# A change to a kernel

A Trainium2 kernel in Tile. Each change is traced through the code before it is run; then its result is given, and at the end why.

## The inputs

From the reference program:

~~~python
D_MODEL = 2048
BATCH = 1
SEQ = 256
DEPTH = 1
DEC_BATCH = 1
DEC_SEQ = 32
PAST_LEN = 128
CHUNK = 64
Q_BLOCK = 128
N_MEM = 256
EPS = 1e-6
NEG_INF = -1e30
GLA_HEADS = 4
GLA_DK = 128
GLA_DV = 256
GLA_GATE_RANK = 16
GLA_GATE_NORM = 16.0
DIFF_HEADS = 4
DIFF_DH = 64
DIFF_DV = 128
MEM_HEADS = 4
MEM_DH = 128
REL_BUCKETS = 32
REL_MAX_DIST = 128
D_FF = 5504
GLA_QK = GLA_HEADS * GLA_DK
GLA_V = GLA_HEADS * GLA_DV
DIFF_QK = DIFF_HEADS * 2 * DIFF_DH
DIFF_V = DIFF_HEADS * DIFF_DV
MEM_W = MEM_HEADS * MEM_DH
MIX_WIDTH = GLA_V + DIFF_V + MEM_W
SPLITS = (GLA_QK, GLA_QK, GLA_V, GLA_V, GLA_GATE_RANK, DIFF_QK, DIFF_QK, DIFF_V, MEM_W)
IN_WIDTH = GLA_QK * 2 + GLA_V * 2 + GLA_GATE_RANK + DIFF_QK * 2 + DIFF_V + MEM_W
kernel_name = 'hybrid_gla_diffattn_memory_macaron_step'
_first_inputs = setup_inputs
_narrow_inputs = setup_inputs
~~~

The reference program's inputs, by name, type and shape:

~~~text
x_prompt: float32 [1, 256, 2048]
x_sample: float32 [1, 32, 2048]
mem_prompt: float32 [1, 256, 2048]
cache_diff_k: float32 [1, 1, 128, 4, 128]
cache_diff_v: float32 [1, 1, 128, 4, 128]
state_gla: float32 [1, 1, 4, 128, 256]
cache_mem_k: float32 [1, 1, 256, 4, 128]
cache_mem_v: float32 [1, 1, 256, 4, 128]
rel_bias_table: float32 [32, 4]
norm_ffn1: float32 [1, 2048]
w_ffn1_in: float32 [1, 2048, 11008]
w_ffn1_out: float32 [1, 5504, 2048]
norm_mix: float32 [1, 2048]
w_in: float32 [1, 2048, 5136]
w_gla_g2: float32 [1, 16, 512]
b_gla_g: float32 [1, 512]
gla_out_norm: float32 [1, 256]
diff_q_norm: float32 [1, 64]
diff_k_norm: float32 [1, 64]
diff_lambda: float32 [1, 4, 64]
diff_out_norm: float32 [1, 128]
mem_norm: float32 [1, 2048]
w_mem_kv: float32 [1, 2048, 1024]
mem_q_norm: float32 [1, 128]
mem_k_norm: float32 [1, 128]
w_o: float32 [1, 2048, 2048]
norm_ffn2: float32 [1, 2048]
w_ffn2_in: float32 [1, 2048, 11008]
w_ffn2_out: float32 [1, 5504, 2048]
norm_final: float32 [1, 2048]
~~~

## The kernel

This version passes the check below. Parts that the changes do not touch are left out, as marked.

~~~python
import math
from collections import deque
from contextlib import ExitStack
import concourse.bass as bass
import concourse.tile as tile
from concourse import mybir
from concourse.masks import make_identity
from concourse._compat import with_exitstack
F32 = mybir.dt.float32
F32R = mybir.dt.float32r
I32 = mybir.dt.int32
AF = mybir.ActivationFunctionType
ALU = mybir.AluOpType
AX = mybir.AxisListType
PSUM = bass.MemoryType.PSUM
DRAM = bass.MemoryType.DRAM
P = 128
NT = 288
D = 2048
KB = 16
NF = 43
EPS = 1e-6
NEG = -1e30
LAM0 = 0.8 - 0.6 * math.exp(-0.0)
TT = ((0, 128), (128, 128), (256, 32))
ACT_SET = "natural_log_exp_and_others"
C_GQ, C_GK, C_GV, C_GR, C_GLR, C_DQ, C_DK, C_DV, C_MQ = 0, 512, 1024, 2048, 3072, 3088, 3600, 4112, 4624
G_MEM, G_F1, G_MQ, G_MIX, G_F2, G_FIN, G_BG, G_GO, G_DO, G_DQ, G_N = 0, 16, 32, 33, 49, 65, 81, 85, 87, 88, 89
AHEAD = 3
# ... lines 30 to 38 left out
):
    nc = tc.nc
    pe, dve, act, sp = nc.tensor, nc.vector, nc.scalar, nc.sync
    def pool(name, bufs=1, **kw):
        return ctx.enter_context(tc.tile_pool(name=name, bufs=bufs, **kw))
    const = pool("const")
    wsp = pool("wsp", 3)
    wrp = pool("wrp", 4)
    c4p = pool("c4p", 6)
    sqp = pool("sqp", 2)
# ... lines 49 to 51 left out
    ps2 = pool("ps2", 1, space=PSUM)
    dram = pool("dram", 1, space=DRAM)
    def c4(name):
        return c4p.tile([P, 1024], F32, tag="c4", name=name)
    def s1(name):
        return ps1.tile([P, 512], F32, tag="s1", name=name)
    def s2(name):
        return ps2.tile([P, 2, 512], F32, tag="s2", name=name)
    def sm(name):
        return smp.tile([P, 32], F32, tag="sm", name=name)
    def sq2(name):
        return sqp.tile([P, 2, NT], F32, tag="sq", name=name)
    def mm(out, lhsT, rhs, start=True, stop=True):
        pe.matmul(out, lhsT, rhs, start=start, stop=stop)
    def tr(out, in_):
        k = in_.shape[0]
        pe.transpose(out, in_, ident[:k, :k])
    def tt(out, a, b, op):
        dve.tensor_tensor(out, a, b, op=op)
    def mul(out, a, b):
        dve.tensor_tensor(out, a, b, op=ALU.mult)
    def ts(out, a, s):
        dve.tensor_scalar(out, a, s, None, op0=ALU.mult)
    def stt(out, a, s, b, op0, op1):
        dve.scalar_tensor_tensor(out, a, s, b, op0=op0, op1=op1)
    def split(hi, lo, src):
        act.copy(hi, src)
        tt(lo, src, hi.bitcast(F32), ALU.subtract)
    def gscale(out, src, g):
        act.activation(out, src, AF.Copy, scale=g)
    def gsplit(hi, lo, src, g):
        gscale(hi, src, g)
        stt(lo, src, g, hi.bitcast(F32), ALU.mult, ALU.subtract)
    def exp_tables():
        act.preload_act_table_set(ACT_SET)
    chunks = []
    def add_group(w, r0, nks, cols, nc_):
        for nk in nks:
            chunks.append((w, r0, nk, cols, nc_))
            r0 += nk * P
    HALVES = ((0, 22), (22, 43))
    def kparts(n):
        return [4] * (n // 4) + ([n % 4] if n % 4 else [])
    def add_ffn(wi, wo):
        F = NF * P
# ... lines 97 to 108 left out
    MIX = [(k, c, g) for k, c, n in (("dq", C_DQ, 2), ("dk", C_DK, 2), ("mq", C_MQ, 2), ("dv", C_DV, 2),
# ... lines 110 to 125 left out
    def load_chunk(i):
        w, r0, nk, cols, nc_ = chunks[i]
        t = wsp.tile([P, 1024], F32, tag="ws", name=f"ws{i}")
        n = nc_ * len(cols)
        v = t[:, :nk * n].rearrange("p (k c) -> p k c", c=n)
        for j, c0 in enumerate(cols):
            sp.dma_start(v[:, :, j * nc_:(j + 1) * nc_],
                         w[r0:r0 + nk * P, c0:c0 + nc_].rearrange("(k p) c -> p k c", p=P))
        staged[i] = t
    def split_chunk(i):
        w, r0, nk, cols, nc_ = chunks[i]
        n = nc_ * len(cols)
        t = staged.pop(i)
        wh = wrp.tile([P, 1024], F32R, tag="wh", name=f"wh{i}")
        wl = wrp.tile([P, 1024], F32R, tag="wl", name=f"wl{i}")
        split(wh[:, :n * nk], wl[:, :n * nk], t[:, :n * nk])
        halved[i] = tuple(a[:, :nk * n].rearrange("p (k c) -> p k c", c=n) for a in (wh, wl))
    def loads_to(i):
        while nxt[0] <= min(i, len(chunks) - 1):
            load_chunk(nxt[0])
            nxt[0] += 1
    def splits_to(i):
        while nxt[1] <= min(i, len(chunks) - 1):
            split_chunk(nxt[1])
            nxt[1] += 1
    def consume():
        i = nxt[2]
        nxt[2] += 1
        a = AHEAD if i >= 6 else 2
        splits_to(i + a)
        loads_to(i + a + 3)
        return chunks[i][2], halved.pop(i)
    class Thread:
        def __init__(self, lag):
            self.q, self.lag, self.ready = deque(), lag, 0
        def add(self, fn, mark=None, lag=None, delay=1, after=None):
            if not self.q:
                self.ready = max(self.ready, nxt[2] + delay)
            self.q.append((fn, mark, self.lag if lag is None else lag, after))
        def can(self):
            return self.q and self.ready <= nxt[2] and (self.q[0][3] is None or self.q[0][3] in done)
        def step(self):
            fn, mark, lag, after = self.q.popleft()
            if after:
                need(after)
            fn()
            self.ready = nxt[2] + lag
            if mark:
                done.add(mark)
        def pipe(self, steps, n, mark=None, lags=None):
            rounds = n + max(age for st in steps for _, age in st)
            for r in range(rounds):
                for k, st in enumerate(steps):
                    todo = [(fn, r - age) for fn, age in st if 0 <= r - age < n]
                    if todo:
                        self.add(lambda todo=todo: [fn(i) for fn, i in todo], lag=lags[k] if lags else None)
            if mark:
                self.add(lambda: None, mark)
    done = set()
    t_main, t_mem, t_diff, t_gla = threads = [Thread(1), Thread(2), Thread(2), Thread(2)]
    def side(most=2):
        for t in threads:
            if most and t.can():
                t.step()
                most -= 1
    def need(mark):
        while mark not in done:
            t = next(t for t in threads if any(x[1] == mark for x in t.q))
            t.step()
    def gemm(nchunk, xs, nblk=2):
        ps = psm.tile([P, 2, 512], F32, tag="m", name=f"m{nxt[2]}")
        k = 0
        for ci in range(nchunk):
            nk, (wh, wl) = consume()
            for part in range(2):
                for b in range(nblk):
                    cs = slice(b * P, (b + 1) * P)
                    o = ps[:, b, :NT]
                    for j in range(nk):
                        xh, xl = xs(k + j)
                        if part == 0:
                            mm(o, wh[:, j, cs], xh, ci == 0 and j == 0, False)
                            mm(o, wh[:, j, cs], xl, False, False)
                        else:
                            mm(o, wl[:, j, cs], xh, False, ci == nchunk - 1 and j == nk - 1)
            k += nk
            if ci < nchunk - 1:
                side()
        return ps
    fstack = [None]
    def open_ffn():
        st = ExitStack()
        fstack[0] = (st, st.enter_context(tc.tile_pool(name=f"h{nxt[2]}", bufs=1)),
                     st.enter_context(tc.tile_pool(name=f"ft{nxt[2]}", bufs=1)))
    def close_ffn():
        fstack[0][0].close()
    open_ffn()
    ft = fstack[0][2]
    gmem = ft.tile([16, P], F32, name="gmem")
    sp.dma_start(gmem, mem_norm.rearrange("o (r c) -> (o r) c", c=P))
    mems = {}
    def load_mem(j, parts=1):
        t = mems[j] = c4(f"mem{j}").rearrange("p (m c) -> p m c", c=512)
        src = mem_prompt[0, :, j * 512:(j + 1) * 512].rearrange("(m p) c -> p m c", p=P)
        n = 512 // parts
        for k in range(parts):
            cs = slice(k * n, (k + 1) * n)
            sp.dma_start(t[:, :, cs], src[:, :, cs])
            if parts > 1:
                loads_to(k)
    load_mem(0, 2)
    load_mem(1)
    loads_to(2)
    xtiles = {}
    def load_x(half, t):
        t0, n = TT[t]
        a = c4(f"x{half}{t}")
        src = x_prompt[0, t0:t0 + n] if t < 2 else x_sample[0]
        sp.dma_start(a[:n, :], src[:, half * 1024:(half + 1) * 1024])
        xtiles[half, t] = a
    garow = ft.tile([17, P], F32, name="garow")
    exp_tables()
    ident = const.tile([P, P], F32, name="ident")
    make_identity(nc, ident)
    ones = const.tile([P, P], F32, name="ones")
    dve.memset(ones, 1.0)
    x_res = const.tile([P, KB, NT], F32, name="x_res")
    uh = const.tile([P, KB, NT], F32R, name="uh")
    ul = const.tile([P, KB, NT], F32R, name="ul")
    acc = const.tile([P, 2, NT], F32, name="acc")
    G = const.tile([P, G_N], F32, name="G")
    dkc = const.tile([P, 4, P], F32, name="dkc")
    dvc = const.tile([P, 512], F32, name="dvc")
    Bx = const.tile([P, 4, 384], F32, name="Bx")
    Bs = const.tile([P, 160], F32, name="Bs")
    lam = const.tile([P, 1], F32, name="lam")
    mkn = ft.tile([P, P], F32, name="mkn")
    gdk = const.tile([P, 64], F32, name="gdk")
    mats = const.tile([P, 544], F32, name="mats")
    bones, tri, smask = mats[:, 0:128], mats[:, 128:256], mats[:, 256:544]
    bcols = bones.rearrange("p (b c) -> p b c", c=64)[:, :, 0]
    def gcol(i):
        return G[:, i:i + 1]
    def rsq(out, src, n, rows=P, scale=1.0):
        w = src.shape[1]
        v, r, t = (sm(f"rs{k}")[:rows, :w] for k in range(3))
        dve.tensor_scalar(v, src, 1.0 / n, EPS, op0=ALU.mult, op1=ALU.add)
        act.activation(r, v, AF.Ln)
        act.activation(r, r, AF.Exp, scale=-0.5)
        mul(t, v, r)
        stt(t, t, -0.5 * scale, r, ALU.mult, ALU.mult)
        stt(out, t, 1.5 * scale, r, ALU.add, ALU.mult)
    T3 = (0, 128, 160)
    def tok_sums(ps, blocks):
        for t, t0 in enumerate(T3):
            for j, b in enumerate(blocks):
                mm(ps[:, t:t + 1], b[:, t0:t0 + P], ones[:, 0:1], j == 0, j == len(blocks) - 1)
    def diags(r, d):
        d = d.rearrange("p (t c) -> p t c", c=P)
        for t in range(3):
            ts(d[:, t, :], ident, r[:, t:t + 1])
        return d
    def tok_spread(ps, diag):
        for t, t0 in enumerate(T3):
            mm(ps[:, t0:t0 + P], ones, diag[:, t, :])
    fresh = [True]
    def prep_sq(i):
        if fresh[0]:
            act.activation(acc, x_res[:, 2 * i:2 * i + 2, :], AF.Square)
            fresh[0] = False
        else:
            sq = sq2("sq")
            act.activation(sq, x_res[:, 2 * i:2 * i + 2, :], AF.Square)
            tt(acc, acc, sq, ALU.add)
    def prep_u(i, g0):
        for b in (2 * i, 2 * i + 1):
            gsplit(uh[:, b, :], ul[:, b, :], x_res[:, b, :], gcol(g0 + b))
    Rt = {}
    def later_R(name, tables=True):
        st = {}
        def a():
            if tables:
                exp_tables()
            ps = s1(f"ss_{name}")
            tok_sums(ps, [acc[:, 0, :], acc[:, 1, :]])
            st["r"] = sm(f"r_{name}")
            rsq(st["r"][:, 0:3], ps[:, 0:3], float(D))
            fresh[0] = True
            st["dg"] = diags(st["r"], sq2("dg").rearrange("p a c -> p (a c)")[:, :384])
        def b():
            ps = s1(f"sp_{name}")
            tok_spread(ps, st["dg"])
            R = const.tile([P, NT], F32, tag="R", name=f"R_{name}")
            act.copy(R, ps[:, :NT])
            Rt[0] = R
        t_main.add(a, lag=2)
        t_main.add(b, f"R_{name}")
    def Rb(n):
        return Rt[0].unsqueeze(1).to_broadcast([P, n, NT])
    hp = fstack[0][1]
    mTh = hp.tile([P, 22, NT], F32R, tag="hh", name="mTh").rearrange("p a t -> p (a t)")[:, :4096]
    mTl = hp.tile([P, 22, NT], F32R, tag="hl", name="mTl").rearrange("p a t -> p (a t)")[:, :4096]
    mTh = mTh.rearrange("p (k m) -> p k m", m=256)
    mTl = mTl.rearrange("p (k m) -> p k m", m=256)
    mss = sm("mss")
    mrs = sm("mrs")
    pt = s1("gT")
    tr(pt[:, :16], gmem)
    act.copy(G[:, :16], pt[:, :16])
    def mem_piece(i):
        j, q = divmod(i, 2)
        pv = s1(f"mt{i}").rearrange("p (k m) -> p k m", m=256)
        for k in range(2):
            for m in range(2):
                tr(pv[:, k, m * P:(m + 1) * P], mems[j][:, m, (2 * q + k) * P:(2 * q + k + 1) * P])
        for k in range(2):
            kb = 2 * i + k
            gsplit(mTh[:, kb, :], mTl[:, kb, :], pv[:, k, :], gcol(G_MEM + kb))
    def mem_squares(j):
        for m in range(2):
            act.activation(mems[j][:, m, :], mems[j][:, m, :], AF.Square, accum_out=mss[:, 4 * m + j:4 * m + j + 1])
    def gains_a():
        pt = s1("gT")
        tr(pt[:, :17], garow)
        act.copy(G[:, 16:33], pt[:, :17])
    def x_step(i):
        half, o = divmod(i, 4)
        ps = s2(f"xt{i}")
        for b in range(2):
            for t, (t0, n) in enumerate(TT):
                c = (2 * o + b) * P
                tr(ps[:, b, t0:t0 + n], xtiles[half, t][:n, c:c + P])
        act.copy(x_res[:, 2 * i:2 * i + 2, :], ps[:, :, :NT])
        prep_u(i, G_F1)
        prep_sq(i)
    mkT_p, mv_p = {}, {}
    def mem_group(g):
        ps = psm.tile([P, 2, 512], F32, tag="m", name=f"mm{g}")
        if g == 0:
            mem_piece(0)
            splits_to(0)
            loads_to(3)
            load_mem(2)
            mem_piece(1)
            splits_to(1)
            loads_to(4)
        for ci in range(8):
            nk, (wh, wl) = consume()
            for part in range(2):
                for m in range(2):
                    ms = slice(m * P, (m + 1) * P)
                    for j in range(nk):
                        k = 2 * ci + j
                        if part == 0:
                            mm(ps[:, m, :], mTh[:, k, ms], wh[:, j, :], k == 0, False)
                            mm(ps[:, m, :], mTl[:, k, ms], wh[:, j, :], False, False)
                        else:
                            mm(ps[:, m, :], mTh[:, k, ms], wl[:, j, :], False, k == 15)
            if g == 0:
                if ci < 6:
                    mem_piece(ci + 2)
                if ci % 2 == 0:
                    mem_squares(ci // 2)
                if ci == 0:
                    load_mem(3)
                for c, h, t in ((1, 0, 0), (2, 0, 1), (2, 0, 2), (3, 1, 0), (5, 1, 1), (6, 1, 2)):
                    if c == ci:
                        load_x(h, t)
                if ci == 3:
                    sp.dma_start(garow[0:16, :], norm_ffn1.rearrange("o (r c) -> (o r) c", c=P))
                    sp.dma_start(garow[16:17, :], mem_q_norm)
                if ci == 6:
                    t_main.add(gains_a)
                    for i in range(8):
                        t_main.add(lambda i=i: x_step(i), f"x{i}")
            if ci < 7:
                side()
        return ps
    def view(name):
        return c4(name).rearrange("p (m c) -> p m c", c=512)
    psk = mem_group(0)
    km = ft.tile([P, 2, 512], F32, tag="km", name="km")
    ks = sm("ks")
    km8 = km.rearrange("p m (h d) -> p (m h) d", d=P)
    def km_0():
        sp.dma_start(mkn, mem_k_norm.partition_broadcast(P))
        dve.reduce_sum(mrs[:, 0:2], mss[:, 0:8].rearrange("p (m j) -> p m j", j=4), axis=AX.X)
        rsq(mrs[:, 2:4], mrs[:, 0:2], float(D))
        for m in range(2):
            ts(km[:, m, :], psk[:, m, :], mrs[:, 2 + m:3 + m])
    def km_a():
        s = ft.tile([P, 2, 512], F32, tag="kq", name="kq")
        act.activation(s, km, AF.Square)
        dve.reduce_sum(ks[:, 0:8], s.rearrange("p m (h d) -> p (m h) d", d=P), axis=AX.X)
        rsq(ks[:, 8:16], ks[:, 0:8], 128.0)
    def km_b():
        for j in range(8):
            stt(km8[:, j, :], km8[:, j, :], ks[:, 8 + j:9 + j], mkn, ALU.mult, ALU.mult)
        sp.dma_start(mem_k_prompt[0, 0].rearrange("(m p) h d -> p m (h d)", p=P), km)
    def km_c():
        mkT_p[0] = c4("mkT_p").rearrange("p (h m) -> p h m", m=256)
        for g in range(2):
            pv = s1(f"mkt{g}").rearrange("p (h m) -> p h m", m=256)
            for h in range(2):
                for m in range(2):
                    tr(pv[:, h, m * P:(m + 1) * P], km8[:, 4 * m + 2 * g + h, :])
            gscale(mkT_p[0][:, 2 * g:2 * g + 2, :], pv, gcol(G_MQ))
    side()
    t_mem.add(km_0, delay=4)
    t_mem.add(km_a)
    psv = mem_group(1)
    mv_p = view("mv_p")
    def mv_0():
        for m in range(2):
            ts(mv_p[:, m, :], psv[:, m, :], mrs[:, 2 + m:3 + m])
    def mv_1():
        sp.dma_start(mem_v_prompt[0, 0].rearrange("(m p) h d -> p m (h d)", p=P), mv_p)
    need("x7")
    mv_0()
    for f in (km_b, km_c, mv_1):
        t_mem.add(f, delay=6)
    later_R("ffn1", tables=False)
    side()
    S = {}
    def lam_a():
        ld = S["ld"] = sq2("ld").rearrange("p a c -> p (a c)")[:, :256]
        sp.dma_start(ld, diff_lambda[0].rearrange("a d -> (a d)").unsqueeze(0).partition_broadcast(P))
        sp.dma_start(gdk, diff_k_norm.partition_broadcast(P))
        sp.dma_start(mats, c_mats[:, 128:672])
    def lam_b():
        l4 = S.pop("ld").rearrange("p (a b d) -> p a b d", a=2, b=2)
        pr = sq2("pr").rearrange("p a c -> p (a c)")[:, :128].rearrange("p (a d) -> p a d", d=64)
        mul(pr, l4[:, :, 0, :], l4[:, :, 1, :])
        lt = S["lt"] = sm("lt")
        dve.reduce_sum(lt[:, 0:2], pr, axis=AX.X)
        act.activation(lt[:, 2:4], lt[:, 0:2], AF.Exp)
        stt(lam, lt[:, 2:3], LAM0, lt[:, 3:4], ALU.add, ALU.subtract)
    def gains_b():
        a = S["grow"] = c4("grow")[:, :P]
        for r, n, src in ((G_MIX, 16, norm_mix), (G_F2, 16, norm_ffn2), (G_FIN, 16, norm_final), (G_BG, 4, b_gla_g),
                          (G_GO, 2, gla_out_norm), (G_DO, 1, diff_out_norm)):
            sp.dma_start(a[r - 33:r - 33 + n, :], src.rearrange("o (r c) -> (o r) c", c=P))
        for c in range(2):
            sp.dma_start(a[G_DQ - 33:G_DQ - 32, c * 64:(c + 1) * 64], diff_q_norm)
    def gains_c():
        pt = s1("gT")
        n = G_N - 33
        tr(pt[:, :n], S.pop("grow")[:n, :])
        act.copy(G[:, 33:], pt[:, :n])
        ts(gcol(G_DO), gcol(G_DO), 1.0 - LAM0)
    def mks_a():
        S["mks"] = view("mks")
        sp.dma_start(S["mks"], cache_mem_k[0, 0].rearrange("(m p) h d -> p m (h d)", p=P))
        S["mv_s"] = view("mv_s")
        sp.dma_start(S["mv_s"], cache_mem_v[0, 0].rearrange("(m p) h d -> p m (h d)", p=P))
    def mks_b(g):
        if g == 0:
            S["mkT_s"] = c4("mkT_s").rearrange("p (h m) -> p h m", m=256)
        pv = s1(f"mks{g}").rearrange("p (h m) -> p h m", m=256)
        for h in range(2):
            for m in range(2):
                tr(pv[:, h, m * P:(m + 1) * P], S["mks"][:, m, (2 * g + h) * P:(2 * g + h + 1) * P])
        gscale(S["mkT_s"][:, 2 * g:2 * g + 2, :], pv, gcol(G_MQ))
    def dks_a():
        S["dks"] = c4("dks")
        sp.dma_start(S["dks"][:, :512], cache_diff_k[0, 0].rearrange("p h d -> p (h d)"))
        sp.dma_start(dvc, cache_diff_v[0, 0].rearrange("p h d -> p (h d)"))
    def dks_b():
        pt_ = s1("dkst")
        for h in range(4):
            tr(pt_[:, h * P:(h + 1) * P], S["dks"][:, h * P:(h + 1) * P])
        gscale(dkc.rearrange("p h k -> p (h k)"), pt_, gcol(G_DQ))
    bias_d = dram.tile([4, 384], F32, name="bias_d")
    def bias_a():
        a = S["oh"] = c4("oh")
        sp.dma_start(a[:32, :384], c_onehot)
        sp.dma_start(a[:32, 384:388], rel_bias_table)
        sp.dma_start(a[:, 800:928], c_mats[:, 0:128])
    def bias_b():
        a = S["oh"]
        ps = s1("brow")
        mm(ps[:4, :384], a[:32, 384:388], a[:32, :384])
        act.copy(a[:4, 400:784], ps[:4, :384])
    def bias_c():
        sp.dma_start(bias_d, S["oh"][:4, 400:784])
    def bias_d_():
        a = S["hank"] = c4("hank").rearrange("p (h c) -> p h c", c=256)
        sp.dma_start(a, bass.AP(bias_d.tensor, bias_d.offset, [[1, P], [384, 4], [1, 256]]))
    def bias_e(g):
        pv = s1(f"bt{g}").rearrange("p (h c) -> p h c", c=256)
        for h in range(2):
            mm(pv[:, h, :], S["oh"][:, 800:928], S["hank"][:, 2 * g + h, :])
        act.copy(Bx[:, 2 * g:2 * g + 2, 128:384], pv)
    def bias_f():
        for h in range(4):
            sp.dma_start(Bs[32 * h:32 * h + 32, :], Bx[0:32, h, 128:288])
    def bias_g():
        dve.memset(Bx[0:64, :, 320:384], NEG)
        dve.tensor_copy(Bx[:, :, 0:128], Bx[:, :, 256:384])
    def wg2_a():
        S["wg2"] = c4("wg2")[:16, :512]
        sp.dma_start(S["wg2"], w_gla_g2[0])
    def s0_a():
        a = S["s0"] = c4("s0_s").rearrange("p (h e) -> p h e", e=256)
        sp.dma_start(a, state_gla[0, 0].rearrange("h d e -> d h e"))
    for f in (lam_a, lam_b, gains_b, gains_c, mks_a, lambda: mks_b(0), lambda: mks_b(1), dks_a, dks_b, bias_a, bias_b, bias_c, bias_d_,
              lambda: bias_e(0), lambda: bias_e(1), bias_f, bias_g):
        t_mem.add(f, lag=4)
    t_mem.add(wg2_a)
    t_mem.add(s0_a, "prep")
    def ffn(tag, mark, g_next, final=False):
        hp, fp = fstack[0][1], fstack[0][2]
        def ft(nm, bufs):
            return fp.tile([P, 2, NT], F32, tag=nm, bufs=bufs, name=f"{nm}_{tag}")
        def u(k):
            return uh[:, k, :], ul[:, k, :]
        for half, (a, b) in enumerate(HALVES):
            hh = hp.tile([P, 22, NT], F32R, tag="hh", name=f"hh{tag}{half}")
            hl = hp.tile([P, 22, NT], F32R, tag="hl", name=f"hl{tag}{half}")
            f = a
            while f < b:
# ... lines 547 to 565 left out
                if f == NF:
                    exp_tables()
                side()
            for g in range(8):
                ps = gemm(len(kparts(b - a)), lambda k: (hh[:, k, :], hl[:, k, :]))
                xs = x_res[:, 2 * g:2 * g + 2, :]
                if final and half == 1 and g == 7:
# ... lines 573 to 590 left out
    t4p = mstack.enter_context(tc.tile_pool(name="t4p", bufs=8))
    mxp = mstack.enter_context(tc.tile_pool(name="mxp", bufs=1))
    tlp = mstack.enter_context(tc.tile_pool(name="tlp", bufs=2))
    ttp = mstack.enter_context(tc.tile_pool(name="ttp", bufs=3))
    def t4(name, dt=F32):
        return t4p.tile([P, 4, NT], dt, tag="t4", name=name)
    def tL(name):
        return tlp.tile([P, 768], F32, tag="tL", name=name)
    def tT(name):
        return ttp.tile([P, 512], F32, tag="tT", name=name)
    cdh = mxp.tile([P, 8, NT], F32R, name="cdh")
    cdl = mxp.tile([P, 8, NT], F32R, name="cdl")
    aTs = [mxp.tile([P, NT], F32, name=f"aT{i}") for i in range(2)]
    for a in aTs:
        dve.memset(a, 0.0)
    dec = mxp.tile([P, 4, 5], F32, name="dec")
    junk = mxp.tile([P, P], F32, name="junk")
    glr = mxp.tile([16, NT], F32, name="glr")
    rsm = mxp.tile([P, 9], F32, name="rsm")
    rsd = mxp.tile([P, 18], F32, name="rsd")
    osum = mxp.tile([P, 18], F32, name="osum")
    M = {}
    MS = 128 ** -0.5
    def head_sums(thread, key, rhs, n, w, out, scale):
        st = {}
        def a(g):
            if g == 0:
                st["sq"] = {}
            sq = st["sq"][g] = sq2("hsq")
            act.activation(sq, M[key][:, 2 * g:2 * g + 2, :], AF.Square)
        def b():
            ps = s1(f"hs_{key}")
            for g in range(2):
                for j in range(2):
                    h = 2 * g + j
                    for t in range(2):
                        c = (t * 4 + h) * w
                        mm(ps[:, c:c + w], st["sq"][g][:, j, t * P:(t + 1) * P], rhs)
                    mm(ps[32 * h:32 * h + 32, 8 * w:9 * w], st["sq"][g][:, j, 256:288], rhs)
            rsq(out, ps[:, 0:9 * w], n, scale=scale)
        thread.add(lambda: (a(0), a(1)))
        thread.add(b)
    def mem_a(i):
        st = M["mem", i] = {}
        q = M["mq"]
        ps = s2("msc")
        if i < 4:
            for b in range(2):
                mm(ps[:, b, :256], q[:, i, b * P:(b + 1) * P], mkT_p[0][:, i, :])
            st["s"], st["rs"] = ps[:, :, :256], rsm[:, 0:8].rearrange("p (t h) -> p t h", h=4)[:, :, i]
        else:
            for h in range(4):
                mm(ps[32 * h:32 * h + 32, 0, :256], q[:, h, 256:288], S["mkT_s"][:, h, :])
            st["s"], st["rs"] = ps[:, 0:1, :256], rsm[:, 8:9]
    def mem_e(i):
        st = M["mem", i]
        sv, rs = st["s"], st["rs"]
        n = sv.shape[1]
        p = st["p"] = tT("mp")[:, :256 * n].rearrange("p (a m) -> p a m", m=256)
        m = st["m"] = sm("mx")
        dve.reduce_max(m[:, 0:n], sv, axis=AX.X)
        stt(m[:, 2:2 + n], m[:, 0:n], -1.0, rs, ALU.mult, ALU.mult)
        for q in range(n):
            act.activation(p[:, q, :], sv[:, q, :], AF.Exp, bias=m[:, 2 + q:3 + q], scale=rs[:, q:q + 1],
                           accum_out=m[:, 4 + q:5 + q])
    def mem_n(i):
        st = M["mem", i]
        m, p = st["m"], st["p"]
        n = p.shape[1]
        dve.reciprocal(m[:, 6:6 + n], m[:, 4:4 + n])
        for q in range(n):
            ts(p[:, q, :], p[:, q, :], m[:, 6 + q:7 + q])
    def mem_b(i):
        st = M["mem", i]
        n = 2 if i < 4 else 1
        pt_ = s1("mpT")[:, :256 * n]
        pv = pt_.rearrange("p (b q) -> p b q", b=2)
        for mb in range(2):
            for b in range(n):
                tr(pv[:, mb, b * P:(b + 1) * P], st["p"][:, b, mb * P:(mb + 1) * P])
        pT = tT("mpTs")[:, :256 * n]
        act.copy(pT, pt_)
        st["pT"] = pT.rearrange("p (b q) -> p b q", b=2)
    def mem_c(i):
        pT = M.pop(("mem", i))["pT"]
        ps = s1("mo")
# ... lines 677 to 686 left out
    DS = 64 ** -0.5
    def dk_a(t):
        t0, n = TT[t]
        st = M["dkt", t] = {}
        ps = st["ps"] = s1("dkt")
        for h in range(4):
            tr(ps[:n, h * P:(h + 1) * P], M["dk"][:, h, t0:t0 + n])
        sq = tT("dkq")
# ... lines 695 to 702 left out
    def dk_b(t):
        t0, n = TT[t]
        o = M.pop(("dkt", t))["o"]
        dst = diff_k_prompt[0, 0, t0:t0 + n] if t < 2 else diff_k_sample[0, 0]
        sp.dma_start(dst.rearrange("p h d -> p (h d)"), o[:n, :])
        pv = s1("dkb").rearrange("p (h k) -> p h k", k=P)
        for h in range(4):
            tr(pv[:, h, :n], o[:n, h * P:(h + 1) * P])
        gscale(M["dk"][:, :, t0:t0 + n], pv[:, :, :n], gcol(G_DQ))
    def dv_a(t):
        t0, n = TT[t]
        if t == 0:
            M["dvt"] = mxp.tile([P, 3, 512], F32, tag="tk", name="dvt")
        ps = s1("dvt")
        for h in range(4):
            tr(ps[:n, h * P:(h + 1) * P], M["dv"][:, h, t0:t0 + n])
        act.copy(M["dvt"][:n, t, :], ps[:n, :])
    def dv_out():
        sp.dma_start(diff_v_prompt[0, 0].rearrange("(t p) h d -> p t (h d)", p=P), M["dvt"][:, 0:2, :])
        sp.dma_start(diff_v_sample[0, 0].rearrange("p h d -> p (h d)"), M["dvt"][:32, 2, :])
    SEG_P, SEG_S = ((0, 128), (128, 384)), ((0, 160),)
    def diff_a(i):
        st = M["diff", i] = {}
        q, k = M["dq"], M["dk"]
        ps = st["s"] = s2("dsc")
# ... lines 728 to 737 left out
    def diff_s(i):
        st = M["diff", i]
        ps = st["s"]
        L = st["L"] = tL("dL")[:, :768 if i < 4 else 320].rearrange("p (c k) -> p c k", c=2)
# ... lines 742 to 752 left out
    def diff_e(i):
        st = M["diff", i]
        L, m, segs = st["L"], st["m"], SEG_P if i < 4 else SEG_S
        ns = len(segs)
        for j, (c0, c1) in enumerate(segs):
            for c in range(2):
                k = c * ns + j
                act.activation(L[:, c, c0:c1], L[:, c, c0:c1], AF.Exp, bias=m[:, 4 + k:5 + k],
                               accum_out=m[:, 8 + k:9 + k])
    def diff_n(i):
        st = M["diff", i]
        L, m, segs = st["L"], st["m"], SEG_P if i < 4 else SEG_S
        ns = len(segs)
        dve.reciprocal(m[:, 12:12 + 2 * ns], m[:, 8:8 + 2 * ns])
        ts(m[:, 12 + ns:12 + 2 * ns], m[:, 12 + ns:12 + 2 * ns], lam[:, 0:1])
        for j, (c0, c1) in enumerate(segs):
            ts(L[:, 1, c0:c1], L[:, 1, c0:c1], m[:, 12 + ns + j:13 + ns + j])
            stt(L[:, 0, c0:c1], L[:, 0, c0:c1], m[:, 12 + j:13 + j], L[:, 1, c0:c1], ALU.mult, ALU.subtract)
    def diff_b(i):
        st = M["diff", i]
# ... lines 773 to 788 left out
        ps = s1("do").rearrange("p (t d) -> p t d", d=P)
# ... lines 790 to 808 left out
    def od_a():
        od = M["od"]
        rsq(osum[:, 9:18], osum[:, 0:9], 128.0)
        mul(od, od, osum[:, 9:18].unsqueeze(2).to_broadcast([P, 9, P]))
    def od_b(g):
        od = M["od"]
        ps = s1("odt")
# ... lines 816 to 825 left out
    def gla_z(hp_):
        if hp_ == 0:
            M["GB"] = t4("GB")
        ps = s2("gz")
        for j in range(2):
            h = 2 * hp_ + j
            mm(ps[:, j, :NT], S["wg2"][:, h * P:(h + 1) * P], glr)
        for j in range(2):
            h = 2 * hp_ + j
            dve.tensor_scalar(M["GB"][:, h, :], ps[:, j, :NT], gcol(G_BG + h), None, op0=ALU.add)
    def gla_g1():
        s, gb = t4("S"), M["GB"]
        M["S"] = s
        act.activation(s, gb, AF.Abs)
        act.activation(s, s, AF.Exp, scale=-1.0)
    def gla_g2():
        s, gb = M["S"], M["GB"]
        act.activation(s, s, AF.Ln, bias=1.0)
        stt(gb, gb, 0.0, s, ALU.min, ALU.subtract)
    def gla_g3():
        s, gb = M["S"], M["GB"]
        for h in range(4):
            dve.tensor_tensor_scan(s[:, h, :], smask, gb[:, h, :], 0.0, op0=ALU.mult, op1=ALU.add)
        act.activation(gb, s, AF.Exp, scale=1.0 / 16.0)
    def gla_g4():
        gb = M["GB"]
        dve.tensor_copy(dec[:, :, 0:4], gb[:, :, 0:256].rearrange("p h (c t) -> p h c t", t=64)[:, :, :, 63])
        dve.tensor_copy(dec[:, :, 4:5], gb[:, :, 287:288])
    def gla_k1(g):
        s = M["S"][:, 2 * g:2 * g + 2, :]
        e = M["E3", g] = sq2("E3")
        for h in range(2):
            b = s[:, h, 0:256].rearrange("p (c t) -> p c t", t=64)
            tt(e[:, h, 0:256].rearrange("p (c t) -> p c t", t=64),
               b[:, :, 63:64].to_broadcast([P, 4, 64]), b, ALU.subtract)
        tt(e[:, :, 256:288], s[:, :, 287:288].to_broadcast([P, 2, 32]), s[:, :, 256:288], ALU.subtract)
        act.activation(e, e, AF.Exp, scale=1.0 / 16.0)
        act.activation(s, s, AF.Exp, scale=-1.0 / 16.0)
    def gla_k2(g):
        s, k = M["S"][:, 2 * g:2 * g + 2, :], M["gk"][:, 2 * g:2 * g + 2, :]
        mul(s, s, k)
        mul(k, k, M.pop(("E3", g)))
    def gla_kdt(t):
        t0, n = TT[t]
        if t == 0:
            M["kdt"] = mxp.tile([P, 3, 512], F32, tag="tk", name="kdt")
        ps = s1("kdt")
        for h in range(4):
            tr(ps[:n, h * P:(h + 1) * P], M["gk"][:, h, t0:t0 + n])
        act.copy(M["kdt"][:n, t, :], ps[:n, :])
    def gla_v(h):
        raw = M.pop(("gv", h))
        hs = slice(h * 256, (h + 1) * 256)
        ps = s1("gvt")
        for t in range(2):
            for b in range(2):
                tr(ps[:, t * 256 + b * P:t * 256 + (b + 1) * P], raw[:, b, t * P:(t + 1) * P])
        for t in range(2):
            act.copy(M["gvt"][t][:, hs], ps[:, t * 256:(t + 1) * 256])
        ps = s1("gvts")
        for b in range(2):
            tr(ps[:32, b * P:(b + 1) * P], raw[:, b, 256:288])
        act.copy(M["gvt"][2][:32, hs], ps[:32, :256])
    def gla_A(h):
        ke, qe = M["S"], M["GB"]
        ps = s1("gA")
        for t, (t0, n) in enumerate(TT):
            mm(ps[:n, t0:t0 + n], ke[:, h, t0:t0 + n], qe[:, h, t0:t0 + n])
        aT = aTs[h % 2]
        for t in range(2):
# ... lines 896 to 903 left out
        st = M["st", h] = c4("st").rearrange("p (c e) -> p c e", e=256)
        act.copy(st[:, 0, :], pe_[:, 0:256])
        act.copy(st[:, 2, :], pe_[:, 256:512])
    def gla_B(h):
        st = M["st", h]
# ... lines 909 to 914 left out
        mm(pS[:, :256], kdt[0:32, 2, h * P:(h + 1) * P], gvt[2][0:32, h * 256:(h + 1) * 256])
        stt(st[:, 1, :], st[:, 0, :], dec[:, h, 1:2], po[:, 0:256], ALU.mult, ALU.add)
        stt(st[:, 2, :], st[:, 1, :], dec[:, h, 2:3], st[:, 2, :], ALU.mult, ALU.add)
        stt(st[:, 3, :], st[:, 2, :], dec[:, h, 3:4], po[:, 256:512], ALU.mult, ALU.add)
        ss = M["ss", h] = tT("gss")
        stt(ss[:, :256], S["s0"][:, h, :], dec[:, h, 4:5], pS[:, :256], ALU.mult, ALU.add)
    def gla_C(h):
        st = M.pop(("st", h))
        aT, qe, gvt, s0 = aTs[h % 2], M["GB"], M["gvt"], S["s0"]
        sp.dma_start(gla_state_prompt[0, 0, h], st[:, 3, :])
        sp.dma_start(gla_state_sample[0, 0, h], M.pop(("ss", h))[:, :256])
        ps = s2("go")
        for b in range(2):
            vs = slice(h * 256 + b * P, h * 256 + (b + 1) * P)
            es = slice(b * P, (b + 1) * P)
            mm(ps[:, b, 0:128], gvt[0][:, vs], aT[:, 0:128], True, False)
            mm(ps[:, b, 64:128], st[:, 0, es], qe[:, h, 64:128], False, True)
            mm(ps[:, b, 128:256], gvt[1][:, vs], aT[:, 128:256], True, False)
            mm(ps[:, b, 128:192], st[:, 1, es], qe[:, h, 128:192], False, False)
            mm(ps[:, b, 192:256], st[:, 2, es], qe[:, h, 192:256], False, True)
            mm(ps[:, b, 256:288], gvt[2][0:32, vs], aT[0:32, 256:288], True, False)
            mm(ps[:, b, 256:288], s0[:, h, es], qe[:, h, 256:288], False, True)
        if h % 2 == 0:
            M["O", h // 2] = t4("O")
        O = M["O", h // 2][:, 2 * (h % 2):2 * (h % 2) + 2, :]
        dve.tensor_copy(O, ps[:, :, :NT])
        sq = M["gsq", h] = sq2("gsq")
        act.activation(sq, O, AF.Square)
    def silu_r():
        for r in M["sgr"]:
            act.activation(r, r, AF.Silu)
        exp_tables()
    def gla_D(h):
        sq = M.pop(("gsq", h))
        ps = s1("gn")
        tok_sums(ps, [sq[:, 0, :], sq[:, 1, :]])
        O = M["O", h // 2][:, 2 * (h % 2):2 * (h % 2) + 2, :]
        mul(O, O, M["sgr"][h // 2][:, 2 * (h % 2):2 * (h % 2) + 2, :])
        r = sm("gr")
        rsq(r[:, 0:3], ps[:, 0:3], 256.0)
        M["gdg", h] = diags(r, tT("gdg")[:, :384])
    def gla_E(h):
        ps = s1("gsp")
        tok_spread(ps, M.pop(("gdg", h)))
        if h % 2 == 0:
            M["cat", h // 2] = (t4("gch", F32R), t4("gcl", F32R))
        for b in range(2):
            j = 2 * (h % 2) + b
            o = M["O", h // 2][:, j, :]
            stt(o, o, gcol(G_GO + b), ps[:, :NT], ALU.mult, ALU.mult)
        js = slice(2 * (h % 2), 2 * (h % 2) + 2)
        ch, cl = M["cat", h // 2]
        split(ch[:, js, :], cl[:, js, :], M["O", h // 2][:, js, :])
    later_R("mix", tables=False)
    def u(k):
        return uh[:, k, :], ul[:, k, :]
    for kind, c0, g in MIX:
        if kind == "glr":
            ps = psm.tile([P, 2, 512], F32, tag="m", name="mglr")
            nk, (wh, wl) = consume()
            for j in range(nk):
                o = ps[:16, 0, :NT]
                mm(o, wh[:, j, :], uh[:, j, :], j == 0, False)
                mm(o, wh[:, j, :], ul[:, j, :], False, False)
                mm(o, wl[:, j, :], uh[:, j, :], False, j == nk - 1)
            mul(glr, ps[:16, 0, :NT], Rt[0][:16, :])
            for f in (lambda: gla_z(0), lambda: gla_z(1), gla_g1, gla_g2):
                t_gla.add(f)
            t_gla.add(gla_g3, "E1")
            t_gla.add(gla_g4)
            side()
            continue
        ps = gemm(4, u)
        need("R_mix")
        pv = ps[:, :, :NT]
        if kind in ("mq", "dq", "dk", "dv", "gk"):
            if g == 0:
                M[kind] = t4(kind)
            mul(M[kind][:, 2 * g:2 * g + 2, :], pv, Rb(2))
        if kind == "gr":
            if g % 2 == 0:
                M.setdefault("sgr", []).append(t4("sgr"))
            raw = M["sgr"][g // 2][:, 2 * (g % 2):2 * (g % 2) + 2, :]
            mul(raw, pv, Rb(2))
        elif kind == "gk" and g == 1:
            for j in range(2):
                t_gla.add(lambda j=j: gla_k1(j))
                t_gla.add(lambda j=j: gla_k2(j), lag=1)
        elif kind == "mq" and g == 1:
            head_sums(t_mem, "mq", ones[:, 0:1], 128.0, 1, rsm, MS)
            t_mem.pipe([[(mem_a, 0), (mem_c, 2), (mem_b, 1), (mem_e, 0)], [(mem_n, 0)]], 5, "mem", lags=(1, 2))
        elif kind == "dq" and g == 1:
            head_sums(t_diff, "dq", bcols, 64.0, 2, rsd, DS)
        elif kind == "dk" and g == 1:
            t_diff.pipe([[(dk_b, 1), (dk_a, 0)]], 3)
        elif kind == "dv" and g == 1:
            for t in range(3):
                t_diff.add(lambda t=t: dv_a(t), lag=1)
            t_diff.pipe([[(diff_a, 0), (diff_c, 2), (diff_b, 1), (diff_s, 0)], [(diff_e, 0)], [(diff_n, 0)]], 5,
                        lags=(1, 1, 2))
            t_diff.add(dv_out, lag=1)
            t_diff.add(od_a)
            for k in range(3):
                t_diff.add(lambda k=k: od_b(k), "diff" if k == 2 else None, lag=1)
        elif kind == "gq":
            need("E1")
            raw = sq2("gqraw")
            mul(raw, pv, Rb(2))
            qe = M["GB"][:, 2 * g:2 * g + 2, :]
            stt(qe, raw, 128 ** -0.5, qe, ALU.mult, ALU.mult)
        elif kind == "gv":
            if g == 0:
                need("mem")
                M["gvt"] = [c4(f"gvt{t}") for t in range(3)]
            raw = M["gv", g] = sq2("gvraw")
            mul(raw, pv, Rb(2))
            t_gla.add(lambda g=g: gla_v(g), lag=1)
            if g == 0:
                for t in range(3):
                    t_gla.add(lambda t=t: gla_kdt(t), lag=1, after="diff")
                t_gla.add(silu_r, lag=0)
            def f1(g=g):
                gla_A(g)
                if g:
                    gla_D(g - 1)
            def f2(g=g):
                if g:
                    gla_E(g - 1)
                gla_B(g)
            t_gla.add(f1, lag=1)
            t_gla.add(f2, lag=1)
            t_gla.add(lambda g=g: gla_C(g), lag=1)
            if g == 3:
                t_gla.add(lambda: gla_D(3), delay=2)
                t_gla.add(lambda: gla_E(3), "gla")
        side()
    for half in range(2):
        if half == 1:
            need("gla")
        for g in range(8):
            if half == 0:
                ps = gemm(2, lambda k: (cdh[:, k, :], cdl[:, k, :]))
            else:
                ps = gemm(2, lambda k: tuple(a[:, k % 4, :] for a in M["cat", k // 4]))
            xs = x_res[:, 2 * g:2 * g + 2, :]
            tt(xs, xs, ps[:, :, :NT], ALU.add)
            if half == 1:
                prep_sq(g)
                prep_u(g, G_F2)
            side()
    mstack.close()
    later_R("ffn2", tables=False)
    open_ffn()
    Y = {}
    last_sq = []
    def final_pair(g):
        if not Y:
            for t in range(3):
                for hf in range(2):
                    Y[t, hf] = c4(f"y{t}{hf}")
        xp = x_res[:, 2 * g:2 * g + 2, :]
        xg = fstack[0][2].tile([P, 2, NT], F32, tag="sg", bufs=2, name="xg")
        for b in range(2):
            ts(xg[:, b, :], xp[:, b, :], gcol(G_FIN + 2 * g + b))
        if g < 7:
            prep_sq(g)
        hf, c0 = divmod(g * 256, 1024)
        def f():
            ps = s1("yt")
            for t in range(2):
                for b in range(2):
                    tr(ps[:, t * 256 + b * P:t * 256 + (b + 1) * P], xg[:, b, t * P:(t + 1) * P])
            for t in range(2):
                act.copy(Y[t, hf][:, c0:c0 + 256], ps[:, t * 256:(t + 1) * 256])
            ps = s1("yts")
            for b in range(2):
                tr(ps[:, b * P:(b + 1) * P], xg[:, b, 160:288])
            act.copy(Y[2, hf][96:128, c0:c0 + 256], ps[96:128, :256])
        t_main.add(f, f"y{g}", delay=2)
        if g == 6:
            def f7():
                ps = s1("yss0")
                tok_sums(ps, [acc[:, 0, :], acc[:, 1, :]])
                act.copy(yr[:, 4:7], ps[:, 0:3])
            t_main.add(f7)
    yr = sm("yr")
    ffn("b", "R_ffn2", None, final=True)
    ps = s1("yss")
    for j in range(2):
        for t, t0 in enumerate(T3):
            mm(ps[:, 4 * j + t:4 * j + t + 1], last_sq[0][:, j, t0:t0 + P], ones[:, 0:1])
    tt(yr[:, 8:11], ps[:, 0:3], yr[:, 4:7], ALU.add)
    tt(yr[:, 8:11], ps[:, 4:7], yr[:, 8:11], ALU.add)
    rsq(yr[:, 0:3], yr[:, 8:11], float(D))
    need("y7")
    for k, (hf, t, parts) in enumerate(((0, 0, 2), (0, 1, 1), (0, 2, 1), (1, 2, 1), (1, 0, 1), (1, 1, 1))):
        rows = slice(0, P) if t < 2 else slice(96, P)
        dst = y_prompt[0, t * P:(t + 1) * P] if t < 2 else y_sample[0]
        n = 1024 // parts
        for c in range(0, 1024, n):
            y = Y[t, hf][rows, c:c + n]
            if k % 2 == 0:
                ts(y, y, yr[rows, t:t + 1])
            else:
                gscale(y, y, yr[rows, t:t + 1])
            sp.dma_start(dst[:, hf * 1024 + c:hf * 1024 + c + n], y)
    close_ffn()
_INS = ['x_prompt', 'x_sample', 'mem_prompt', 'cache_diff_k', 'cache_diff_v', 'state_gla', 'cache_mem_k',
# ... lines 1123 to 1125 left out
_OUTS = [(1, 256, 2048), (1, 32, 2048), (1, 1, 256, 4, 128), (1, 1, 256, 4, 128), (1, 1, 4, 128, 256),
         (1, 1, 256, 4, 128), (1, 1, 256, 4, 128), (1, 1, 32, 4, 128), (1, 1, 32, 4, 128), (1, 1, 4, 128, 256)]
def _bucket(rel):
    n = abs(rel)
    b = n
    if n >= 8:
        b = 8 + sum(n >= e for e in (12, 16, 23, 32, 46, 64, 91))
    return b + (16 if rel > 0 else 0)
def _consts():
    import numpy as _np
# ... lines 1136 to 1145 left out
    for i in range(383):
        oh[_bucket(i - 255), i] = 1.0
    return m, oh
def kernel(**inputs):
    import numpy as _np
# ... lines 1151 to 1153 left out
    from concourse.bass_utils import run_bass_kernel_spmd as _run
    nc = _bacc.Bacc("TRN2", target_bir_lowering=False, num_devices=1, dynamic_dma_scratch_size=1024)
    arrays, args = {}, []
    given = [(name, _np.ascontiguousarray(inputs[name])) for name in _INS]
    for name, a in given + list(zip(("c_mats", "c_onehot"), _consts())):
        arrays[f"in_{name}_dram"] = a
        args.append(nc.dram_tensor(f"in_{name}_dram", a.shape, _mybir.dt.from_np(a.dtype), kind="ExternalInput").ap())
    for i, shape in enumerate(_OUTS):
        args.append(nc.dram_tensor(f"out_{i}_dram", shape, _mybir.dt.float32, kind="ExternalOutput").ap())
# ... lines 1163 to 1165 left out
    r = _run(nc, [arrays], core_ids=[0])
    return tuple(r.results[0][f"out_{i}_dram"] for i in range(len(_OUTS)))
~~~

## The check

Each version is built for the chip and then run in the instruction-level simulator with its race detector on. The run must end, and the outputs must be finite and agree with the reference within bounds. A version can fail by a data race, a semaphore race, a deadlock, NaN or inf, wrong values, a read of memory that it has not written, or a refusal by the build. The simulator fills memory that was never written with NaN and refuses most reads of bytes that still belong to an earlier tile. Tile gives a tile its slot at its first write; tiles of one tag take their slots in the order in which the code first writes them, while other ready work may be reordered; a deadlock over slots is found when the kernel is built.

## Change 1, to the kernel above

~~~diff
--- before.py
+++ after.py
@@ -252,7 +252,7 @@
     x_res = const.tile([P, KB, NT], F32, name="x_res")
     uh = const.tile([P, KB, NT], F32R, name="uh")
     ul = const.tile([P, KB, NT], F32R, name="ul")
-    acc = const.tile([P, 2, NT], F32, name="acc")
+    acc = const.tile([P, NT], F32, name="acc")
     G = const.tile([P, G_N], F32, name="G")
     dkc = const.tile([P, 4, P], F32, name="dkc")
     dvc = const.tile([P, 512], F32, name="dvc")
@@ -266,60 +266,44 @@
     bcols = bones.rearrange("p (b c) -> p b c", c=64)[:, :, 0]
     def gcol(i):
         return G[:, i:i + 1]
-    def rsq(out, src, n, rows=P, scale=1.0):
+    def rsq(out, src, n, rows=P, scale=1.0, tiles=None):
         w = src.shape[1]
-        v, r, t = (sm(f"rs{k}")[:rows, :w] for k in range(3))
+        v, r, t = tiles or (sm(f"rs{k}")[:rows, :w] for k in range(3))
         dve.tensor_scalar(v, src, 1.0 / n, EPS, op0=ALU.mult, op1=ALU.add)
         act.activation(r, v, AF.Ln)
         act.activation(r, r, AF.Exp, scale=-0.5)
         mul(t, v, r)
         stt(t, t, -0.5 * scale, r, ALU.mult, ALU.mult)
         stt(out, t, 1.5 * scale, r, ALU.add, ALU.mult)
+    def rsq_all(out, sums, v, n):
+        ps = s1("sums")
+        mm(ps[:, :NT], ones, sums)
+        rsq(out, ps[:, :NT], n, tiles=(v, out, sums))
     T3 = (0, 128, 160)
-    def tok_sums(ps, blocks):
+    def tok_sums(ps, block):
         for t, t0 in enumerate(T3):
-            for j, b in enumerate(blocks):
-                mm(ps[:, t:t + 1], b[:, t0:t0 + P], ones[:, 0:1], j == 0, j == len(blocks) - 1)
-    def diags(r, d):
-        d = d.rearrange("p (t c) -> p t c", c=P)
-        for t in range(3):
-            ts(d[:, t, :], ident, r[:, t:t + 1])
-        return d
-    def tok_spread(ps, diag):
-        for t, t0 in enumerate(T3):
-            mm(ps[:, t0:t0 + P], ones, diag[:, t, :])
+            mm(ps[:, t:t + 1], block[:, t0:t0 + P], ones[:, 0:1])
     fresh = [True]
     def prep_sq(i):
+        sq = sq2("sq")
+        act.activation(sq, x_res[:, 2 * i:2 * i + 2, :], AF.Square)
         if fresh[0]:
-            act.activation(acc, x_res[:, 2 * i:2 * i + 2, :], AF.Square)
+            tt(acc, sq[:, 0, :], sq[:, 1, :], ALU.add)
             fresh[0] = False
         else:
-            sq = sq2("sq")
-            act.activation(sq, x_res[:, 2 * i:2 * i + 2, :], AF.Square)
-            tt(acc, acc, sq, ALU.add)
+            for j in range(2):
+                tt(acc, acc, sq[:, j, :], ALU.add)
     def prep_u(i, g0):
         for b in (2 * i, 2 * i + 1):
             gsplit(uh[:, b, :], ul[:, b, :], x_res[:, b, :], gcol(g0 + b))
     Rt = {}
-    def later_R(name, tables=True):
-        st = {}
-        def a():
-            if tables:
-                exp_tables()
-            ps = s1(f"ss_{name}")
-            tok_sums(ps, [acc[:, 0, :], acc[:, 1, :]])
-            st["r"] = sm(f"r_{name}")
-            rsq(st["r"][:, 0:3], ps[:, 0:3], float(D))
+    def later_R(name):
+        def f():
+            R = const.tile([P, NT], F32, tag="R", name=f"R_{name}")
+            rsq_all(R, acc, sq2("rw")[:, 0, :], float(D))
             fresh[0] = True
-            st["dg"] = diags(st["r"], sq2("dg").rearrange("p a c -> p (a c)")[:, :384])
-        def b():
-            ps = s1(f"sp_{name}")
-            tok_spread(ps, st["dg"])
-            R = const.tile([P, NT], F32, tag="R", name=f"R_{name}")
-            act.copy(R, ps[:, :NT])
             Rt[0] = R
-        t_main.add(a, lag=2)
-        t_main.add(b, f"R_{name}")
+        t_main.add(f, f"R_{name}")
     def Rb(n):
         return Rt[0].unsqueeze(1).to_broadcast([P, n, NT])
     hp = fstack[0][1]
@@ -334,13 +318,12 @@
     act.copy(G[:, :16], pt[:, :16])
     def mem_piece(i):
         j, q = divmod(i, 2)
-        pv = s1(f"mt{i}").rearrange("p (k m) -> p k m", m=256)
-        for k in range(2):
-            for m in range(2):
-                tr(pv[:, k, m * P:(m + 1) * P], mems[j][:, m, (2 * q + k) * P:(2 * q + k + 1) * P])
         for k in range(2):
             kb = 2 * i + k
-            gsplit(mTh[:, kb, :], mTl[:, kb, :], pv[:, k, :], gcol(G_MEM + kb))
+            ps = s1(f"mt{kb}")[:, :256]
+            for m in range(2):
+                tr(ps[:, m * P:(m + 1) * P], mems[j][:, m, (2 * q + k) * P:(2 * q + k + 1) * P])
+            gsplit(mTh[:, kb, :], mTl[:, kb, :], ps, gcol(G_MEM + kb))
     def mem_squares(j):
         for m in range(2):
             act.activation(mems[j][:, m, :], mems[j][:, m, :], AF.Square, accum_out=mss[:, 4 * m + j:4 * m + j + 1])
@@ -407,10 +390,11 @@
     km = ft.tile([P, 2, 512], F32, tag="km", name="km")
     ks = sm("ks")
     km8 = km.rearrange("p m (h d) -> p (m h) d", d=P)
-    def km_0():
+    def km_r():
         sp.dma_start(mkn, mem_k_norm.partition_broadcast(P))
         dve.reduce_sum(mrs[:, 0:2], mss[:, 0:8].rearrange("p (m j) -> p m j", j=4), axis=AX.X)
         rsq(mrs[:, 2:4], mrs[:, 0:2], float(D))
+    def km_0():
         for m in range(2):
             ts(km[:, m, :], psk[:, m, :], mrs[:, 2 + m:3 + m])
     def km_a():
@@ -431,8 +415,8 @@
                     tr(pv[:, h, m * P:(m + 1) * P], km8[:, 4 * m + 2 * g + h, :])
             gscale(mkT_p[0][:, 2 * g:2 * g + 2, :], pv, gcol(G_MQ))
     side()
-    t_mem.add(km_0, delay=4)
-    t_mem.add(km_a)
+    t_mem.add(km_r, lag=3)
+    t_mem.add(km_0)
     psv = mem_group(1)
     mv_p = view("mv_p")
     def mv_0():
@@ -442,9 +426,9 @@
         sp.dma_start(mem_v_prompt[0, 0].rearrange("(m p) h d -> p m (h d)", p=P), mv_p)
     need("x7")
     mv_0()
-    for f in (km_b, km_c, mv_1):
+    for f in (mv_1, km_a, km_b, km_c):
         t_mem.add(f, delay=6)
-    later_R("ffn1", tables=False)
+    later_R("ffn1")
     side()
     S = {}
     def lam_a():
@@ -946,26 +930,22 @@
         exp_tables()
     def gla_D(h):
         sq = M.pop(("gsq", h))
-        ps = s1("gn")
-        tok_sums(ps, [sq[:, 0, :], sq[:, 1, :]])
+        tt(sq[:, 0, :], sq[:, 0, :], sq[:, 1, :], ALU.add)
         O = M["O", h // 2][:, 2 * (h % 2):2 * (h % 2) + 2, :]
         mul(O, O, M["sgr"][h // 2][:, 2 * (h % 2):2 * (h % 2) + 2, :])
-        r = sm("gr")
-        rsq(r[:, 0:3], ps[:, 0:3], 256.0)
-        M["gdg", h] = diags(r, tT("gdg")[:, :384])
+        r = M["gr", h] = tT("gr")[:, :NT]
+        rsq_all(r, sq[:, 0, :], sq[:, 1, :], 256.0)
     def gla_E(h):
-        ps = s1("gsp")
-        tok_spread(ps, M.pop(("gdg", h)))
+        r = M.pop(("gr", h))
         if h % 2 == 0:
             M["cat", h // 2] = (t4("gch", F32R), t4("gcl", F32R))
         for b in range(2):
-            j = 2 * (h % 2) + b
-            o = M["O", h // 2][:, j, :]
-            stt(o, o, gcol(G_GO + b), ps[:, :NT], ALU.mult, ALU.mult)
+            o = M["O", h // 2][:, 2 * (h % 2) + b, :]
+            stt(o, o, gcol(G_GO + b), r, ALU.mult, ALU.mult)
         js = slice(2 * (h % 2), 2 * (h % 2) + 2)
         ch, cl = M["cat", h // 2]
         split(ch[:, js, :], cl[:, js, :], M["O", h // 2][:, js, :])
-    later_R("mix", tables=False)
+    later_R("mix")
     def u(k):
         return uh[:, k, :], ul[:, k, :]
     for kind, c0, g in MIX:
@@ -1063,7 +1043,7 @@
                 prep_u(g, G_F2)
             side()
     mstack.close()
-    later_R("ffn2", tables=False)
+    later_R("ffn2")
     open_ffn()
     Y = {}
     last_sq = []
@@ -1094,7 +1074,7 @@
         if g == 6:
             def f7():
                 ps = s1("yss0")
-                tok_sums(ps, [acc[:, 0, :], acc[:, 1, :]])
+                tok_sums(ps, acc)
                 act.copy(yr[:, 4:7], ps[:, 0:3])
             t_main.add(f7)
     yr = sm("yr")
~~~

### Trace

1. The hunks, in order.
- `acc` shrinks from [P,2,NT] to [P,NT].
- `rsq` takes caller tiles. The new `rsq_all` does a ones-matmul into an `s1` bank, then `rsq` with `tiles=(v, out, sums)`. `tok_sums` takes one block; `diags` and `tok_spread` go.
- `prep_sq` always takes an `sq` tile and adds its halves into `acc`.
- `later_R` becomes one step, using tag `R`, an `sq2("rw")` tile and `acc` as scratch.
- `mem_piece` takes one `s1` tile per k.
- `km_0` splits into `km_r` and `km_0`; delays change; `km_a` moves behind `mv_1`.
- `gla_D`/`gla_E` use `rsq_all`; `r` lives in a `tT` tile (bufs 3).
- The calls to `later_R` and `f7` are adapted.

2. Is the aliasing in `rsq_all` sound? Here `r` is `out` and `t` is `sums`.
- The matmul gives ps[m,n] = Σ_p sums[p,n] on all 128 partitions, 288 fp32 columns (1152 bytes) of one bank.
- `v = ps/n + EPS`, then `out = exp(-0.5 ln v)`.
- `mul(t, v, r)` overwrites `sums` after the matmul has read it; Tile tracks that edge.
- `stt(t, t, -0.5, r)`, then `stt(out, t, 1.5, r)` with `out` equal to `r`: elementwise, on an identical access pattern.
- All SBUF inputs start at partition 0, and only `tensor_scalar` reads PSUM, as its single input. The result is r(1.5 − 0.5·v·r²), as before.

3. `acc` is now clobbered. Every reader after a reset follows a `prep_sq` with `fresh[0]` true, where `tt(acc, sq[:,0,:], sq[:,1,:])` overwrites all 288 columns. `f` sets `fresh[0] = True` in trace order, one step earlier than or level with the old step `a`. For ffn1, `need("x7")` precedes `later_R`, so all eight pairs are in. In the final pass, `f7` follows `prep_sq(6)` and reads `acc[:, t0:t0+128]` for t0 = 0, 128, 160, ending at 288. `ffn` lines 547–565 and 573–590 are left out; a use of `acc` or the removed helpers there cannot be traced.

4. Tag `R` (bufs 1). The new R is now first written by `act.activation(r, v, Ln)` in the first step instead of the second. Its earlier holder's readers must all be traced before that. `R_mix` runs after `ffn("a")` has returned, and `R_ffn2` after the MIX loop, whose last `Rb(2)` lies before the output projection. `Rt[0]` is set inside the marked step, so `need("R_mix")` still guards it. No cycle arises.

5. Tag `sq` (bufs 2). `prep_sq`'s tile is written and read inside one call, and `rw` likewise inside `f`. For ffn1, `later_R` is queued with delay 1 before `lam_a`, and `t_main` comes first in `side()`, so `rw` precedes `ld` and `pr`. The old `dg` tile lived across two steps; `rw` lives in one, so pressure falls. In `gla_D`, `gsq` is held to the end of `rsq` within the same step, and no new `sq` tile is requested in between: `rsq_all` is given `sq[:, 1, :]` as `v`, and `r` and `t` are `out` and `sums`.

6. `mem_piece`, i = 0: kb = 0 transposes `mems[0][:, m, 0:128]` into columns 0:128 and 128:256, then `gsplit` with `gcol(0)`; kb = 1 uses 128:256. For i = 7: j = 3, q = 1, columns 256:384 and 384:512, kb 14 and 15. These match the old indices. Each tile is consumed before the next is requested. `gsplit` has ScalarE and VectorE read one bank; the Trainium skill (PSUM — Partial Sum Buffer) warns that such reads collide, but the `stt` reads `hi`, which the activation writes, so they are ordered.

7. Is `mrs[:, 2:4]` traced before `mv_0` reads it? Group 0 consumes 8 chunks, so nxt[2] = 8 at `t_mem.add(km_r, lag=3)` and ready = 9. In group 1, `side()` runs at nxt = 9..15 with most = 2, one step per thread.
- At 9, `t_main` steps and `km_r` runs; ready becomes 12.
- At 12, `km_0` runs, reading `psk` and `mrs[:, 2+m]`.
- `mv_0` comes at nxt = 16.
`mss` was completed by `mem_squares(3)` at ci = 6 of group 0. `psk` is read at 12, as in the passing code, where delay 4 gave 12. The writer precedes both readers.

8. The reordered list. The queue is empty at 16, so ready = 22: `mv_1` at 22, `km_a` 24, `km_b` 26, `km_c` 28, against the old 22, 24, 26 ending at `mv_1`. The order `km_0`, `km_a`, `km_b`, `km_c` holds, and `mkn` is loaded in `km_r`. `kq` and `km` come from the module-level `ft`, the first FFN pool. The prep queue adds 19 steps at lag 4, about 76 chunks, so it ends near 105 rather than 103. The first FFN has roughly 43×256×16/1024 = 172 chunks for the input weights alone, so the pool is still open.

9. Lifetime of `ks`, tag `sm`. The `smp` pool line is left out (49–51). `ks` is now first written at 24, while `mss` has been dead since 9 and `mrs` since `mv_0` at 16. At `km_a` four tiles are live: `ks` and three `rs`. The old `km_a` at 14 had `mrs` as well, five in all. At `km_r`, `mss`, `mrs` and three `rs` are live, as in the old `km_0`. The `x_step` calls take no `sm`. Demand does not rise.

10. Tag `c4` (6 slots). The write order is unchanged: `mv_p`, `mkT_p`, `grow`, `mks`, `mv_s`, `mkT_s`. Only time shifts.

11. Tag `tT` (3 slots) in GLA. The order per head is f1 (`gla_A(g)`, `gla_D(g-1)`: `gr`), f2 (`gla_E(g-1)` releases `gr`; `gla_B`: `gss`), then `gla_C` releases `gss`. `gr` takes the place of `gdg`, at the same allocation point with the same last-reader step. Its first write moves from VectorE to ScalarE's Ln, whose inputs come from the same step. Slot width is 512 ≥ 288. One `s1` request, `gsp`, disappears.

12. Values in `gla_D`. `gsq` is the Square of raw `O`, written in `gla_C` before the gate `mul`. Adding half 1 into half 0 gives, after the ones-matmul, the sum over 256 features per token. `v` then overwrites `sq[:,1,:]`, whose last read is the `tt` above, and `t` overwrites `sq[:,0,:]` after the matmul. `gla_E` multiplies `o·gain·r` with `r` in SBUF at partition 0, shape [128,288] on both inputs. The formula equals the old one.

13. Space: `acc` loses 1152 bytes and nothing is added. The removed blocks carried only Tile-made waits. `tables=False` was passed at every printed call, so no table load is lost.

14. Weighing. No printed line gives a certain fault. The riskiest new access is `mul(t, v, r)` writing into `acc` as scratch; `tt(acc, sq[:, 0, :], sq[:, 1, :], ALU.add)` under `fresh[0]` closes it. Next is the scheduling shift in `t_mem`, closed by the counts in steps 7 to 10. A slot deadlock through left-out lines remains possible. The version is expected to pass.

Verdict before the run: it passes the check (chance of passing: 80 in 100).

### Result

The version passed the check.

## Why change 1 passed

A near version deadlocked:

~~~text
DeadlockException: Deadlock detected!
Tile ws369_12115 (needed by I-12116, InstDMACopy from kernel.py::132) is waiting for a slot of tag 'ws' of pool 'wsp' (bufs=3); all of that tag's slots are held by ws366_11965, ws367_12019, ws368_12060.
Tile rw_12104 (needed by I-12105, InstTensorScalarPtr from kernel.py::272) is waiting for a slot of tag 'sq' of pool 'sqp' (bufs=2); all of that tag's slots are held by gsq_12012, gvraw_11991.
Tile go_12190 (needed by I-12191, InstMatmult from kernel.py::65) is waiting for a slot of tag 's2' of pool 'ps2' (bufs=1); all of that tag's slots are held by gKo_12147.
[cut]
~~~

From that version to this one:

~~~diff
--- before.py
+++ after.py
@@ -276,9 +276,8 @@
         stt(t, t, -0.5 * scale, r, ALU.mult, ALU.mult)
         stt(out, t, 1.5 * scale, r, ALU.add, ALU.mult)
-    def rsq_all(out, sums, n):
+    def rsq_all(out, sums, v, n):
         ps = s1("sums")
         mm(ps[:, :NT], ones, sums)
-        w = sq2("rw")
-        rsq(out, ps[:, :NT], n, tiles=(w[:, 0, :], w[:, 1, :], sums))
+        rsq(out, ps[:, :NT], n, tiles=(v, out, sums))
     T3 = (0, 128, 160)
     def tok_sums(ps, block):
@@ -302,5 +301,5 @@
         def f():
             R = const.tile([P, NT], F32, tag="R", name=f"R_{name}")
-            rsq_all(R, acc, float(D))
+            rsq_all(R, acc, sq2("rw")[:, 0, :], float(D))
             fresh[0] = True
             Rt[0] = R
@@ -936,5 +935,5 @@
         mul(O, O, M["sgr"][h // 2][:, 2 * (h % 2):2 * (h % 2) + 2, :])
         r = M["gr", h] = tT("gr")[:, :NT]
-        rsq_all(r, sq[:, 0, :], 256.0)
+        rsq_all(r, sq[:, 0, :], sq[:, 1, :], 256.0)
     def gla_E(h):
         r = M.pop(("gr", h))
~~~

The weakest place is tag `sq`, where `sqp = pool("sqp", 2)` gives two slots. In the `gv` groups, `gvraw` is held until `gla_v` reads it, and `gsq` from `gla_C` is held into `gla_D`. The message shows that state: "all of that tag's slots are held by gsq_12012, gvraw_11991".

The near version called `w = sq2("rw")` inside `rsq_all`, so `gla_D` asked for a third slot (`rw_12104`, needed by I-12105). The deciding rule comes from the code. `gsq` is also `sums`, so `mul(t, v, r)` writes it after `v` exists, and it cannot be released before `rw` has a slot. Only `gvraw` could free one. The message is cut, so that link is likely rather than shown: the `gla_v` of a later group, which reads that `gvraw`, is queued on `t_gla` behind the `f1` that calls `gla_D`. The `ws` and `s2` waits are likely consequences. Tile found the deadlock at build, so no program reached a chip.

This version calls `rsq_all(r, sq[:, 0, :], sq[:, 1, :], 256.0)` with `tiles=(v, out, sums)`. `v` reuses the half already added into `sq[:, 0, :]`, and `r` is `out`, so `gla_D` requests no `sq` slot. The remaining `sq2("rw")` stands in `later_R`, which runs before the `gv` groups (`R_ffn1`, `R_mix`) or after `need("gla")` (`R_ffn2`). A chip run: not run.

The trace in hindsight. Step 5 decided it: `gla_D` requests no new `sq` tile while `gsq` is held. It did not count `gvraw` as the second holder, and step 14 ranked the `acc` scratch above this risk.

Step 8 is false in "19 steps at lag 4, about 76 chunks, so it ends near 105 rather than 103": 17 steps have lag 4 and `wg2_a`, `s0_a` have lag 2, so the queue runs from 30 to about 100, against 98. The conclusion stands.

Steps 3, 4, 8 and 9 rested on left-out lines (`ffn`, `add_ffn`, the `smp` pool). The pass settles those doubts and the slot deadlock left open in step 14, for the simulator.

To carry over. When a shared helper takes a scratch tile from a pool tag, count at each call site the tiles of that tag still live, including the caller's own input and tiles held across queued steps, against `bufs`.
